# A change to a kernel

A Trainium2 kernel in raw Bass. Each change is traced through the code before it is run; then its result is given, and at the end why.

## The inputs

From the reference program:

~~~python
D_MODEL = 1024
BATCH = 1
SEQ = 256
DEPTH = 2
CTX_LEN = 256
GRID_W = 64
RET_HEADS = 4
RET_DK = 128
RET_DV = 128
RET_W = RET_HEADS * RET_DV
RET_CHUNK = 128
NA_HEADS = 8
NA_DH = 64
NA_W = NA_HEADS * NA_DH
NA_WIN_ROWS = 8
NA_WIN_COLS = 16
NA_ROW_BLOCK = 8
GQA_HEADS = 8
GQA_KV_HEADS = 2
GQA_DH = 64
GQA_W = GQA_HEADS * GQA_DH
GQA_KV_W = GQA_KV_HEADS * GQA_DH
Q_BLOCK = 128
ROPE_THETA = 10000.0
EPS = 1e-6
N_BRANCH = 3
IN_SPLITS = (RET_W, RET_W, RET_W, RET_W, NA_W, NA_W, NA_W, NA_W, GQA_W, GQA_KV_W, GQA_KV_W, GQA_W, N_BRANCH * D_MODEL)
IN_COLS = 4 * RET_W + 4 * NA_W + 2 * GQA_W + 2 * GQA_KV_W + N_BRANCH * D_MODEL
N_MIXERS = 2
N_A = (DEPTH + 1) // 2
N_B = DEPTH // 2
D_FF = 2816
LRU_WIDTH = D_MODEL
LRU_HEADS = 16
LRU_HEAD_DIM = LRU_WIDTH // LRU_HEADS
LRU_C = 8.0
CONV_WIDTH = 4
SG_WIDTH = D_MODEL
SG_HEADS = 8
SG_HEAD_DIM = SG_WIDTH // SG_HEADS
CHUNK = 128
NORM_EPS = 1e-6
_drawn_inputs = setup_inputs
def setup_inputs(seed=0):
    out = dict(first_inputs(seed))
    for name, value in second_inputs(seed + 1).items():
        if name != "x":
            out[name + "_2"] = value
    return out
def setup_inputs(seed=0):
    import zlib
    import numpy as np
    out = dict(_drawn_inputs(seed))
    spreads = {}
    factors = {'norm_w': 2.894,
     'ret_gn_w': 5.487,
     'na_rpb': 8.0,
     'q_norm_w': 8.0,
     'k_norm_w': 8.0,
     'rec_gate_a_b_2': 60.81,
     'rec_gate_x_b_2': 32.919,
     'sg_v_norm_2': 3.601}
    for name, (base, spread) in spreads.items():
        noise = np.random.default_rng([zlib.crc32(name.encode()), seed]).standard_normal(out[name].shape)
        drawn = base * np.exp(spread * noise) if base else spread * noise
        out[name] = jnp.asarray(drawn.astype(out[name].dtype))
    for name, factor in factors.items():
        out[name] = (out[name] * factor).astype(out[name].dtype)
    return out
~~~

## The kernel

This version passes the check below. Parts that the changes do not touch are left out, as marked.

~~~python
from contextlib import ExitStack
import numpy as np
import concourse.bass as bass
from concourse import mybir
F32 = mybir.dt.float32
F32R = mybir.dt.float32r
ALU = mybir.AluOpType
ACT = mybir.ActivationFunctionType
AX_X = mybir.AxisListType.X
P = 128
D = 1024
KC = D // P
SEQ = 256
BOTH = 2 * SEQ
DEPTH = 2
GRID_W = 64
NA_HEADS = 8
DH = 64
D_FF = 2816
FC = D_FF // P
EPS = 1e-6
RAW = 6
# ... lines 23 to 37 stand in the diff
        ada = [("ada", *section, k) for section in ADA_BESIDE for k in range(KC)] if layer == 0 else []
        slots = list(ADA_SLOTS) if layer == 0 else [0] * len(ADA_SLOTS)
        def beside(tile):
            count = slots.pop(0)
            found = [tile] + ada[:count]
            del ada[:count]
            return found
        for c in range(4):
            for n, name in enumerate(("nk", "nv", "nq", "ng")):
                out.append((name, layer, c))
# ... lines 48 to 50 left out
        for q in range(4):
            out += beside(("mg", layer, KC + 2 * q)) + beside(("mg", layer, KC + 2 * q + 1))
            out.append(("w_na_o", layer, q))
        out += beside(("gk", layer, 0)) + beside(("gv", layer, 0))
        for c in range(4):
            out += [("gq", layer, c), ("gg", layer, c)]
            for q in {0: [], 1: [0], 2: [1], 3: [2, 3]}[c]:
# ... lines 58 to 64 stand in the diff
            for i in range(FC - 1):
                ffn += [("ffn_g", layer, f, i + 1), ("ffn_u", layer, f, i + 1), ("ffn_o", layer, f, i)]
            out += ffn + [("ffn_o", layer, f, FC - 1)]
            if f == 0 and layer == 0:
# ... lines 69 to 74 left out
TILES = tile_order()
NT = len(TILES)
SPLIT_TILES = [t for t, tile in enumerate(TILES) if tile[0] != "ada"]
SPLIT_NO = {t: n for n, t in enumerate(SPLIT_TILES)}
NS = len(SPLIT_TILES)
# ... lines 80 to 83 left out
def lay_out_weights(a):
    out = np.empty((NT, P, D), np.float32)
    gqa_rows = np.concatenate(GQA_COLS)
    for t, (kind, layer, *which) in enumerate(TILES):
        n = which[0]
        cols = slice(P * n, P * n + P)
        if kind == "ada":
            out[t] = a["ada_w"][layer][P * which[1]:P * which[1] + P, D * n:D * n + D]
        elif kind in ("gq", "gg"):
            out[t] = column_tile(a["w_in"][layer], IN_AT[kind] + GQA_COLS[n])
        elif kind in IN_AT:
# ... lines 95 to 97 left out
        elif kind in ("w_na_o", "w_ret_o"):
# ... lines 99 to 101 left out
        elif kind in ("ffn_g", "ffn_u"):
# ... lines 103 to 166 left out
def lay_out_bias(rpb):
    pad = np.pad(rpb, ((0, 0), (0, 0), (0, 0), (GRID_W - 16, GRID_W - 16)))
    shifted = np.stack([pad[..., GRID_W - 1 - q:2 * GRID_W - 1 - q] for q in range(GRID_W)], axis=3)
# ... lines 170 to 172 left out
class Step:
    def __init__(self, kind, n, rows=None, m_spread=None, spread=None, chunks=None, first=None, last=None,
# ... lines 175 to 179 left out
                 t_use=None, t_uses=None, tile=None, turn=None, u=None, up=None, what=None):
        self.kind, self.n = kind, n
        self.rows, self.m_spread, self.spread = rows, m_spread, spread
        self.chunks, self.first, self.last, self.units, self.how = chunks, first, last, units, how
        self.add_n, self.at, self.b, self.base = add_n, at, b, base
        self.before, self.bias, self.blocks, self.bn_at = before, bias, blocks, bn_at
        self.br, self.branch, self.c, self.cols = br, branch, c, cols
        self.dc, self.evac, self.f, self.first_half = dc, evac, f, first_half
        self.g, self.gate, self.h, self.half_n = g, gate, h, half_n
        self.hp, self.j, self.job, self.k = hp, j, job, k
        self.key_at, self.keys, self.layer, self.live = key_at, keys, layer, live
        self.m, self.m_n, self.mixer, self.norm = m, m_n, mixer, norm
        self.o_use, self.outs, self.part, self.s_use = o_use, outs, part, s_use
        self.slot, self.src, self.t = slot, src, t
        self.t_use, self.t_uses, self.tile, self.turn = t_use, t_uses, tile, turn
        self.u, self.up, self.what = u, up, what
class Schedule:
    def __init__(self):
# ... lines 198 to 201 left out
        self.split_n = AHEAD
# ... lines 203 to 208 left out
    def count(self, kind):
        n = self.counts.get(kind, 0)
        self.counts[kind] = n + 1
        return n
# ... lines 213 to 216 left out
    def add(self, kind, **fields):
        step = Step(kind=kind, n=self.count(kind), **fields)
        self.steps.append(step)
        return step
    def add_after_split(self, kind, **fields):
        step = Step(kind=kind, n=self.count(kind), **fields)
        self.lagged.append(step)
        return step
    def flush(self):
        self.steps += self.lagged
# ... lines 227 to 234 stand in the diff
            if self.background:
                self.background.pop(0)()
    def drain(self):
        if self.background:
            self.flush()
        while self.background:
            self.fill()
    def later(self, parts, add_step):
        self.due.append([parts, add_step])
    def turn_due(self):
        while self.due:
            self.due.pop(0)[1]()
    def part_done(self):
        for entry in self.due:
            entry[0] -= 1
        while self.due and self.due[0][0] <= 0:
            self.due.pop(0)[1]()
    def product(self, what, src, n, blocks=KC, parts=(3, 3, 2), **fields):
        kind = TILES[self.tile][0]
        assert kind == what, (kind, what, self.tile)
        first_half = blocks < KC and self.half == 0
        job = Step(kind="job", n=self.use("G"), tile=self.tile, src=src, cols=n, blocks=blocks, what=what,
                   first_half=first_half, half_n=self.count("half") if first_half else None, **fields)
# ... lines 258 to 260 left out
        self.flush()
        at = 0
# ... lines 263 to 272 left out
def schedule_layer(s, layer, h_norm):
# ... lines 274 to 334 left out
        after = dict(zip(units, units[1:] + [None]))
# ... lines 336 to 364 left out
        g.bias = s.add("bias", g=g)
# ... lines 366 to 371 left out
    ada = [(section, k) for section in ADA_BESIDE for k in range(KC)] if layer == 0 else []
    slots = list(ADA_SLOTS) if ada else [0] * len(ADA_SLOTS)
    def ada_tiles():
        count = slots.pop(0)
# ... lines 376 to 394 left out
        for dc in (2 * q, 2 * q + 1):
# ... lines 396 to 401 left out
        for i, dc in enumerate((2 * q, 2 * q + 1)):
# ... lines 403 to 413 left out
    def norm_job(name, g, what, n):
# ... lines 415 to 423 left out
        def rotate(st):
            rot = s.add("rotate", norm=st, g=g, what=what, m=s.use("M"))
# ... lines 426 to 448 left out
    s.drain()
    norm = new_norm(s, live if layer == 0 else SEQ)
    for dc in range(KC):
# ... lines 452 to 457 stand in the diff
def ada_tile(s, section, k):
# ... lines 459 to 464 stand in the diff
    if k == KC - 1:
        done = s.section
        done.tile = s.tile - 1
        s.add("ada_rows", u=done)
        def turn():
            done.m = s.use("M")
            s.add("ada_turn", u=done)
        s.later(2, turn)
def new_norm(s, cols, how=None, weight=None):
    return Step("norm", s.count("norm"), cols=cols, how=how, layer=weight, units=[], chunks=[])
def rms(s, norm):
    s.flush()
    norm_mean(s, norm)
    norm_spread(s, norm)
def norm_mean(s, norm):
    norm.m, norm.rows = s.use("M"), s.count("rows")
    s.add("norm_mean", norm=norm)
def norm_spread(s, norm):
    norm.m_spread = s.use("M")
    s.add("norm_spread", norm=norm)
def square(s, norm, k, chunks, up, after_split=False):
    add = s.add_after_split if after_split else s.add
    last = k + chunks == KC
    i = len(norm.units)
    st = add("square", norm=norm, k=k, blocks=chunks, up=up, first=i == 0, last=last, slot=i % 2,
             before=norm.units[i - 2] if i >= 3 else None,
             add_n=s.count("sq_add") if i and not last else None)
    norm.units.append(st)
def follow(s, norm, q, ups, after_split=False):
    if norm.how == "h":
        for k in (2 * q, 2 * q + 1):
            add = s.add_after_split if after_split else s.add
            norm.chunks.append(add("split_x", norm=norm, k=k, up=ups[k], h=s.count("h")))
    square(s, norm, 2 * q, 2, ups[2 * q + 1], after_split)
def normed(s, norm, k):
    split = norm.how == "ada"
# ... lines 501 to 509 stand in the diff
    s.add("prescale", norm=norm, k=k)
def build_schedule():
    s = Schedule()
    norm = new_norm(s, BOTH)
    for k in range(KC):
# ... lines 515 to 529 stand in the diff
    for layer in range(DEPTH):
        norm.how, norm.layer = "ada", layer
        if layer:
            s.add("ada_scale", layer=layer)
            rms(s, norm)
        for k in range(KC):
# ... lines 536 to 543 stand in the diff
    rms(s, norm)
    before, norm = norm, new_norm(s, SEQ, "h", ("ffn1_norm", 0))
    for q in range(KC // 2):
        ups = [normed(s, before, k) for k in (2 * q, 2 * q + 1)]
        follow(s, norm, q, [None] * (2 * q) + ups)
    for layer in range(DEPTH):
        norm = schedule_ffn(s, norm, "h", ("mix_norm", layer))
        mixer = schedule_recurrent if layer == 0 else schedule_spatial
        norm = mixer(s, norm, ("ffn2_norm", layer))
        norm = schedule_ffn(s, norm, *((("h", ("ffn1_norm", 1))) if layer == 0 else ("out", ("final_norm", 0))))
# ... lines 554 to 559 left out
def schedule_ffn(s, norm, how, weight):
    norm.m, norm.rows = s.use("M"), s.count("rows")
    norm.m_spread = s.use("M")
    ffn = s.add("ffn", t=s.tile, norm=norm, job=s.uses["G"], s_use=s.uses["S"])
    s.tile += 3 * FC
    s.split_n += 3 * FC
    after = new_norm(s, SEQ, how, weight)
# ... lines 567 to 634 left out
    norm = new_norm(s, SEQ, "h", weight)
# ... lines 636 to 646 left out
def block_kernel(nc, weights, params, consts, tokens, rpb, gate_a, gate_x, spatial, spatial_b, out):
# ... lines 648 to 650 left out
    with ctx:
        def sb(name, shape, dt=F32, stack=None):
            return (stack or ctx).enter_context(nc.sbuf_tensor(name, shape, dt))
        def sem(name):
            return ctx.enter_context(nc.semaphore(name))
# ... lines 656 to 661 left out
        h_hi = sb("h_hi", [P, KC, BOTH], F32R)
        h_lo = sb("h_lo", [P, KC, BOTH], F32R)
        par = sb("par", [P, NPARAM])
        con = sb("con", [P, NCONST])
        c_silu = sb("c_silu", [P, KC, 32])
        ada = sb("ada", [P, DEPTH, 24, 2])
        ada_a = sb("ada_a", [P, KC, 2])
# ... lines 669 to 676 left out
        rstd = sb("rstd", [P, BOTH])
        scaled = sb("scaled", [P, 2, BOTH])
# ... lines 679 to 690 left out
        bias = hb("bias", [P, 2, 2, 6 * GRID_W])
# ... lines 692 to 716 left out
        ada_rows = [merge_tanh[:, 0, :], bias[:, :, :, :].rearrange("p a b c -> p (a b c)")[:, 0:BOTH]]
# ... lines 718 to 752 left out
        bank = [ctx.enter_context(nc.psum_tensor(f"bank{i}", [P, 512], F32)) for i in range(8)]
        G, S, T, O, M = bank[0:2], bank[2:4], bank[4:6], bank[6], bank[7]
        raw_landed = [sem(f"raw_landed{i}") for i in range(RAW)]
# ... lines 756 to 768 left out
        m_free = sem("m_free")
        par_landed = sem("par_landed")
        con_landed = sem("con_landed")
        tok_landed = [sem(f"tok_landed{i}") for i in range(4)]
# ... lines 773 to 780 stand in the diff
        squared = sem("squared")
        sq_added = sem("sq_added")
        rstd_rows = sem("rstd_rows")
        f_ready = sem("f_ready")
        h_hi_ready = sem("h_hi_ready")
        h_lo_ready = sem("h_lo_ready")
        renormed = sem("renormed")
        a_ready = sem("a_ready")
# ... lines 789 to 847 left out
        def residual_ready(up, k):
            if up.kind == "tokens":
                return tok_landed[up.n], 16
            if up.kind in ("gated_residual", "plain_residual"):
                return evacuated(up.job)
            if up.kind == "normed":
                return renormed, k + 1
# ... lines 855 to 864 stand in the diff
        def rstd_of(norm):
            return scaled[:, 1, 0:SEQ] if norm.how == "v" else rstd[:, 0:norm.cols]
        def g_buf(g, which):
            if which == "q":
# ... lines 869 to 880 left out
        def gated_out(st):
            return (m_free, st.m + 1) if st.g.branch == "ret" else (o_free, st.g.o_use + 1)
        def key_blocks(u):
            return range(u.key_at // P, u.key_at // P + u.keys // P)
        Q_SCALE = {"na": DH ** -0.5, "ret": 1.0}
        K_SCALE = {"na": 1.0, "ret": float(np.float32(P) ** np.float32(-0.5))}
        DECAY = 3 * P
        ffn_bank = [M, T[0], T[1], O]
# ... lines 889 to 893 left out
        def _(sp):
# ... lines 895 to 899 left out
            with sp.Fori(0, full - 1) as r:
                for i in range(RAW):
                    sp.wait_ge(tile_used, r * RAW + (i + 1))
                    sp.dma_start(raw[:, i, :], weights[r * RAW + (RAW + i), :, :]).then_inc(raw_landed[i], 16)
            for t in range(full * RAW, NT):
                sp.wait_ge(tile_used, t - RAW + 1)
                sp.dma_start(raw[:, t % RAW, :], weights[t, :, :]).then_inc(raw_landed[t % RAW], 16)
# ... lines 907 to 912 left out
        def _(pool):
# ... lines 914 to 917 left out
            def bias_step(st):
# ... lines 919 to 922 left out
                pool.dma_start(bias[:, slot, :, :], rpb[g.layer, g.c]).then_inc(bias_landed[slot], 16)
                pool.wait_ge(con_landed, 16)
# ... lines 925 to 944 left out
            def rotate_step(st):
                pool.wait_ge(m_free, st.norm.spread.m + 1)
                pool.tensor_tensor(head_rows[:, st.n % 2, 0:SEQ], head_out[:, st.n % 2, 0:SEQ], C_("cos"), ALU.mult)\
                    .then_inc(cos_ready, 1)
            def merge_step(st):
# ... lines 950 to 953 left out
                pool.tensor_tensor(v, v, branch_sum[:, st.dc % 2, 0:st.cols], ALU.add).then_inc(added, 1)
            def row_rstd_of(m, n):
                pool.wait_ge(m_free, m + 1)
# ... lines 957 to 971 left out
            def ffn_step(st):
# ... lines 973 to 975 left out
                pool.wait_ge(m_free, st.norm.m_spread + 1)
                def scale_silu(i, r=None):
# ... lines 978 to 980 left out
                    pool.tensor_tensor(v, v, rstd[:, 0:SEQ], ALU.mult).then_inc(silu_scaled, 1)
# ... lines 982 to 990 left out
            def mixer_parameters(st):
                if st.n % 2:
                    return
                pool.wait_ge(h_lo_ready, st.norm.chunks[KC - 1].h + 1)
# ... lines 995 to 1024 left out
            for st in steps:
                if st.kind == "scores" and st.u.bias:
# ... lines 1027 to 1030 left out
        def _(act):
# ... lines 1032 to 1034 left out
            act.dma_start(con[:, :], consts).then_inc(con_landed, 16)
# ... lines 1036 to 1042 left out
            nc.scalar.activation(lam[:, 1, :], lam[:, 0, :], ACT.Exp, scale=-1.0).then_inc(set_up_act, 1)
            act.wait_ge(set_up_act, 5)
            act.wait_ge(set_up_dve, 1)
            nc.scalar.activation(lam[:, 0, :], lam[:, 1, :], ACT.Ln, bias=lam[:, 2, 0:1]).then_inc(set_up_act, 1)
            last = {"gate": None, "decay": None}
            def split_step(st):
                split(st.t, None)
            def ada_rows_step(st):
                u = st.u
                if u.n:
# ... lines 1053 to 1059 stand in the diff
                    return
                base, landed = (0, 0) if r is None else (r * (3 * ROUND), r * (16 * 3 * ROUND // RAW))
                act.wait_ge(raw_landed[t % RAW], landed + 16 * (t // RAW + 1))
                n = SPLIT_NO[t]
                if n >= SPLIT:
                    act.wait_ge(tile_used, base + (SPLIT_TILES[n - SPLIT] + 1))
                nc.scalar.activation(w_hi[:, n % SPLIT, :], raw[:, t % RAW, :], ACT.Copy).then_inc(hi_ready, 1)
            def square_step(st):
# ... lines 1068 to 1071 left out
                src = sg_v[:, st.k:st.k + n, :] if st.norm.how == "v" else x[:, st.k:st.k + n, 0:c]
                nc.scalar.activation(square_of(st).rearrange("p (a b) -> p a b", a=n), src, ACT.Square)\
                    .then_inc(squared, 1)
            def split_x_step(st):
                act.wait_ge(*residual_ready(st.up, st.k))
                nc.scalar.activation(h_hi[:, st.k, 0:SEQ], x[:, st.k, 0:SEQ], ACT.Copy, scale=norm_weight(st.norm, st.k))\
                    .then_inc(h_hi_ready, 1)
            def normed_step(st):
                norm, k = st.norm, st.k
                if norm.how == "out":
                    act.wait_ge(t_full, st.t_use + 1)
                    nc.scalar.activation(rows_out[:, :, P * k:P * k + P],
                                         T[st.t_use % 2][:, 0:SEQ].rearrange("p (t d) -> p t d", t=2), ACT.Copy)\
                        .then_inc(t_free[st.t_use % 2], 1)
                if norm.how != "ada":
                    return
                act.wait_ge(prescaled, KC * norm.layer + k + 1)
                act.wait_ge(a_ready, 2 * norm.layer + 2)
# ... lines 1090 to 1102 stand in the diff
                act.wait_ge(*complete(st.job))
                dst = g_buf(g, "q" if st.what == "query" else "k")
                scale = (Q_SCALE if st.what == "query" else K_SCALE)[g.branch]
                nc.scalar.activation(dst[:, 0, 0:n], G[st.job.n % 2][:, 0:n], ACT.Copy, scale=scale)\
                    .then_inc(qk_hi, 1)
            def rotate_step(st):
                dst, n = g_buf(st.g, "k" if st.what == "key" else "q"), st.norm.cols
                act.wait_ge(rot_sum, st.n + 1)
                nc.scalar.activation(dst[:, 0, 0:n], head_out[:, st.n % 2, 0:n], ACT.Copy).then_inc(rot_hi, 1)
            def value_rows_step(st):
                act.wait_ge(*complete(st.job))
                nc.scalar.activation(stage[:, :], G[st.job.n % 2][:, :], ACT.Copy).then_inc(g_free[st.job.n % 2], 1)
            def gate_step(st):
# ... lines 1116 to 1119 left out
                nc.scalar.activation(half_tanh[:, 0:st.cols], G[st.job.n % 2][:, 0:st.cols], ACT.Tanh, scale=0.5)\
                    .then_inc(th_ready, 1)
            def merge_gate_step(st):
# ... lines 1123 to 1125 left out
                nc.scalar.activation(merge_tanh[:, st.slot, 0:st.cols], G[st.job.n % 2][:, 0:st.cols], ACT.Tanh,
                                     scale=0.5).then_inc(g_free[st.job.n % 2], 1)
# ... lines 1128 to 1133 left out
            def scores_step(st):
                u = st.u
                for hp in range(2):
                    act.wait_ge(max_ready, 2 * u.n + hp + 1)
                    use, i = u.s_use + hp, stat(u, hp)
                    nc.scalar.activation(probs[:, hp, 0:u.keys], S[use % 2][:, 0:u.keys], ACT.Exp,
                                         bias=row_stat[:, 0, i:i + 1], accum_out=row_stat[:, 1, i:i + 1])\
# ... lines 1141 to 1153 left out
            def decay_step(st):
# ... lines 1155 to 1158 left out
                if st.n == 0:
                    act.wait_ge(con_landed, 16)
# ... lines 1161 to 1166 left out
                nc.scalar.activation(decay_s[:, 0, :], abs_dif[:, :], ACT.Exp, scale=lg(0, f)).then_inc(decay_exp, 1)
                nc.scalar.activation(decay_s[:, 1, :], abs_dif[:, :], ACT.Exp, scale=lg(0, b)).then_inc(decay_exp, 1)
# ... lines 1169 to 1181 left out
            def ffn_step(st):
# ... lines 1183 to 1187 left out
                def hid(i, r=None):
                    cnt = 0 if r is None else r * ROUND
                    act.wait_ge(hid_ready, cnt + (FC * f + i + 1))
                    nc.scalar.activation(hid_hi[:, i % 2, :], hidden[:, i % 2, :], ACT.Copy).then_inc(hid_hi_ready, 1)
# ... lines 1192 to 1218 left out
            def rec_decay_step(st):
                act.wait_ge(gates_ready, st.c + 1)
                act.wait_ge(set_up_dve, 9)
                scale = lam[:, 0, st.c:st.c + 1]
                nc.scalar.activation(th[:, st.c, :], g_a[:, st.c, :], ACT.Tanh, scale=scale).then_inc(decays, 1)
                act.wait_ge(decays, 2 * st.c + 1)
                nc.scalar.activation(g_a[:, st.c, :], g_a[:, st.c, :], ACT.Exp, scale=scale).then_inc(decays, 1)
            def rec_root_step(st):
                act.wait_ge(root_in, st.n + 1)
                nc.scalar.activation(th[:, st.c, :], th[:, st.c, :], ACT.Sqrt, scale=-1.0).then_inc(root_out, 1)
# ... lines 1229 to 1232 left out
            def mix_split(c, n):
                act.wait_ge(mix_ready, n + 1)
                nc.scalar.activation(mix_hi[:, c, :], mix_t[:, n % 2, :], ACT.Copy).then_inc(mix_hi_ready, 1)
# ... lines 1236 to 1243 left out
            def sg_turn_step(st):
                act.wait_ge(t_full, st.t_use + 1)
                nc.scalar.activation(sg_vt[:, st.c % 2, :], T[st.t_use % 2][:, 0:SEQ], ACT.Copy)\
                    .then_inc(t_free[st.t_use % 2], 1)
# ... lines 1248 to 1261 left out
        def _(dve):
# ... lines 1263 to 1276 left out
            def split(t, r=None):
# ... lines 1278 to 1281 left out
                dve.tensor_tensor(w_lo[:, t % RAW, :], raw[:, t % RAW, :], w_hi[:, SPLIT_NO[t] % SPLIT, :].bitcast(F32),
                                  ALU.subtract).then_inc(lo_ready, 1)
            def square_step(st):
                if st.first or st.last or not adds_on_dve(st):
                    return
                dve.wait_ge(squared, st.n + 1)
                n = st.blocks * st.norm.cols
                if st.add_n:
# ... lines 1290 to 1298 stand in the diff
                dve.wait_ge(m_full, u.m + 1)
                dve.wait_ge(par_landed, 16)
                b = par[:, at:at + KC].rearrange("p (h c) -> p h c", h=2).unsqueeze(3).to_broadcast([P, 2, 4, 2])
                dst = ada[:, u.layer, KC * u.c:KC * u.c + KC, :].rearrange("p (h c) j -> p h c j", h=2)
                sums = M[:, :].rearrange("p (c q h z) -> p q h c z", c=4, q=2, h=2)
                dve.tensor_tensor(dst, sums[:, 0, :, :, 0:2], b, ALU.add).then_inc(ada_part, 1)
                dve.wait_ge(ada_part, u.n + 1)
                dve.tensor_tensor(dst, sums[:, 1, :, :, 0:2], dst, ALU.add).then_inc(m_free, 1)
# ... lines 1307 to 1309 left out
            def ada_scale_step(st):
                at = PARAM_AT["norm_w"] + KC * st.layer
                dve.wait_ge(m_free, ada_m[st.layer])
                for j in range(2):
                    dve.scalar_tensor_tensor(out=ada_a[:, :, j], in0=ada[:, st.layer, KC:2 * KC, j], scalar=1.0,
                                             in1=par[:, at:at + KC], op0=ALU.add, op1=ALU.mult).then_inc(a_ready, 1)
# ... lines 1316 to 1318 left out
            def norm_spread_step(st):
                norm = st.norm
                dve.wait_ge(m_full, norm.m_spread + 1)
                dve.tensor_copy(rstd_of(norm), M[:, 0:norm.cols]).then_inc(m_free, 1)
            def mean_rows_of(m, rows, n):
# ... lines 1324 to 1326 left out
                dve.tensor_scalar(row_mean[:, 0:n], M[:, 0:n], EPS, None, ALU.add).then_inc(m_free, 1)
            def split_x_step(st):
# ... lines 1329 to 1331 left out
                dve.scalar_tensor_tensor(out=h_lo[:, k, 0:SEQ], in0=x[:, k, 0:SEQ], scalar=norm_weight(st.norm, k),
                                         in1=h_hi[:, k, 0:SEQ].bitcast(F32), op0=ALU.mult, op1=ALU.subtract)\
                    .then_inc(h_lo_ready, 1)
            def scaled_product(st, dst, norm=None):
                if norm is not None:
                    dve.wait_ge(m_free, norm.m_spread + 1)
                dve.wait_ge(*complete(st.job))
                dve.tensor_tensor(dst, G[st.job.n % 2][:, 0:SEQ], rstd[:, 0:SEQ], ALU.mult)\
# ... lines 1340 to 1346 left out
            def normed_step(st):
                norm, k, c = st.norm, st.k, st.norm.cols
                if norm.how == "ada":
                    ada_normed(st)
                    return
                if k == 0:
                    dve.wait_ge(m_free, norm.m_spread + 1)
                if norm.how == "out":
                    if k >= 2:
                        dve.wait_ge(t_full, st.t_use - 1)
                    dve.scalar_tensor_tensor(out=scaled[:, k % 2, 0:c], in0=x[:, k, 0:c], scalar=norm_weight(norm, k),
                                             in1=rstd[:, 0:c], op0=ALU.mult, op1=ALU.mult).then_inc(f_ready, 1)
                    return
                elif norm.how == "residual":
                    dve.scalar_tensor_tensor(out=x[:, k, 0:SEQ], in0=x[:, k, 0:SEQ], scalar=norm_weight(norm, k),
                                             in1=rstd[:, 0:SEQ], op0=ALU.mult, op1=ALU.mult).then_inc(renormed, 1)
                    return
                else:
                    dve.scalar_tensor_tensor(out=sg_v[:, k, :], in0=sg_v[:, k, :], scalar=norm_weight(norm, k),
# ... lines 1366 to 1384 stand in the diff
            def gate_step(st):
                th_count[0] += 1
                dve.wait_ge(th_ready, th_count[0])
# ... lines 1388 to 1394 left out
            def merge_step(st):
# ... lines 1396 to 1400 left out
                dst = m[:, st.dc, 0:c] if st.br == 0 else branch_sum[:, st.dc % 2, 0:c]
                dve.scalar_tensor_tensor(out=dst, in0=merge_tanh[:, st.dc % 2, 0:c], scalar=1.0,
                                         in1=G[st.job.n % 2][:, 0:c], op0=ALU.add, op1=ALU.mult)\
                    .then_inc(g_free[st.job.n % 2], 1)
                if st.br == 2:
                    dve.wait_ge(m_hi_ready, st.m_n + 1)
                    dve.scalar_tensor_tensor(out=m_lo[:, st.dc, 0:c], in0=m[:, st.dc, 0:c], scalar=0.5,
                                             in1=m_hi[:, st.dc, 0:c].bitcast(F32), op0=ALU.mult,
                                             op1=ALU.subtract).then_inc(m_lo_ready, 1)
# ... lines 1410 to 1423 left out
            def evacuate_step(st):
# ... lines 1425 to 1427 left out
                scale = (Q_SCALE if st.what == "query" else K_SCALE)[g.branch]
# ... lines 1429 to 1431 left out
            def scores_step(st):
                u = st.u
                banks = [S[(u.s_use + hp) % 2] for hp in range(2)]
                if u.bias:
                    dve.wait_ge(bias_ready, u.g.bias.n + 1)
# ... lines 1437 to 1460 left out
            def turn_out_step(st):
# ... lines 1462 to 1470 left out
                scale = gn_half[:, 4 * g.layer + g.c:4 * g.layer + g.c + 1] if g.branch == "ret" else 0.5
# ... lines 1472 to 1477 left out
                dve.tensor_tensor(o_lo[o][:, g.c, 0:g.live], gated[:, 0:g.live],
                                  o_hi[o][:, g.c, 0:g.live].bitcast(F32), ALU.subtract).then_inc(o_lo_ready, 1)
# ... lines 1480 to 1506 left out
            def head_spread_step(st):
# ... lines 1508 to 1512 left out
                dve.scalar_tensor_tensor(out=head_out[:, norm.n % 2, 0:n], in0=head_rows[:, norm.n % 2, 0:n], scalar=w,
                                         in1=M[:, 0:n], op0=ALU.mult, op1=ALU.mult).then_inc(m_free, 1)
            def rotate_step(st):
# ... lines 1516 to 1518 left out
                dve.tensor_tensor(head_sq[:, 0:SEQ], M[:, 0:SEQ], C_("sin"), ALU.mult).then_inc(m_free, 1)
                dve.wait_ge(cos_ready, st.n + 1)
                dve.wait_ge(m_free, st.m + 1)
# ... lines 1522 to 1527 left out
            def ffn_step(st):
# ... lines 1529 to 1544 left out
                def low(i, r=None):
                    cnt = 0 if r is None else r * ROUND
                    dve.wait_ge(hid_hi_ready, cnt + (FC * f + i + 1))
                    dve.tensor_tensor(hid_lo[:, i % 2, :], hidden[:, i % 2, :], hid_hi[:, i % 2, :].bitcast(F32),
                                      ALU.subtract).then_inc(hid_lo_ready, 1)
# ... lines 1550 to 1561 left out
                dve.wait_ge(m_free, st.norm.m_spread + 1)
# ... lines 1563 to 1659 left out
        def _(pe):
# ... lines 1661 to 1667 left out
            def product_step(st):
# ... lines 1669 to 1677 left out
                for i in range(st.at, st.at + st.part):
                    if job.src == "h":
                        if job.norm:
                            pe.wait_ge(h_lo_ready, job.norm.chunks[i].h + 1)
# ... lines 1682 to 1687 left out
                    elif job.src == "mix":
# ... lines 1689 to 1698 left out
            def ada_tile_step(st):
                u, k = st.u, st.k
                if k == 0:
                    pe.wait_ge(set_up_act, 2)
                    if u.t_use >= 2:
                        pe.wait_ge(t_free[u.t_use % 2], u.t_use // 2)
                pe.wait_ge(raw_landed[st.tile % RAW], 16 * (st.tile // RAW + 1))
                for j in range(2):
                    strip = 32 * (2 * (k % 2) + j)
                    ins = nc.tensor.matmul(T[u.t_use % 2][strip:strip + 32, :], c_silu[:, k, :],
                                           raw[:, st.tile % RAW, 512 * j:512 * j + 512], start=(k < 2),
                                           stop=(k >= KC - 2), skip_group_check=True)
                    if j == 0 and k == KC - 1:
                        ins.then_inc(t_full, 1)
# ... lines 1713 to 1730 stand in the diff
            def norm_mean(norm):
                c, halves = norm.cols, norm.units[0].blocks
                pe.wait_ge(sq_added, norm.units[-2].add_n + 1)
                pe.wait_ge(squared, norm.units[-1].n + 1)
                squares = [v[:, c * j:c * j + c] for v in (sum_sq, square_of(norm.units[-1])) for j in range(halves)]
                if norm.m:
                    pe.wait_ge(m_free, norm.m)
                for b in range(c // P):
                    for v in squares:
                        ins = nc.tensor.matmul(M[:, b:b + 1], v[:, P * b:P * b + P], C_("ones"),
                                               start=v is squares[0], stop=v is squares[-1])
                ins.then_inc(m_full, 1)
            def norm_spread(norm):
                pe.wait_ge(rstd_rows, norm.rows + 1)
                pe.wait_ge(m_free, norm.m_spread)
                for b in range(norm.cols // P):
                    ins = nc.tensor.matmul(M[:, P * b:P * b + P], row_rstd[:, b:b + 1].to_broadcast([P, P]), ident,
                                           start=True, stop=True)
                ins.then_inc(m_full, 1)
            def normed_step(st):
                if st.norm.how != "out":
                    return
                pe.wait_ge(f_ready, st.f + 1)
                pe.wait_ge(t_free[st.t_use % 2], st.t_use // 2)
                for b in range(2):
                    ins = nc.tensor.transpose(T[st.t_use % 2][:, P * b:P * b + P],
                                              scaled[:, st.k % 2, P * b:P * b + P], ident)
                ins.then_inc(t_full, 1)
            def value_turn_step(st):
                pe.wait_ge(*evacuated(st.evac.job))
                pe.wait_ge(m_free, st.m)
# ... lines 1762 to 1793 left out
            def values_step(st):
                u = st.u
                g = u.g.kv if u.g.branch == "gqa" else u.g
                for hp in range(2):
                    pe.wait_ge(*t_out(u.t_use + hp))
                if u.first and u.g.o_use:
                    pe.wait_ge(o_free, u.g.o_use)
                pe.wait_ge(m_free, g.v_turn.m + 1)
# ... lines 1802 to 1810 left out
            def turn_out_step(st):
# ... lines 1812 to 1815 left out
                pe.wait_ge(m_free, st.m)
# ... lines 1817 to 1830 left out
            def ret_out_step(st):
                g = st.g
                pe.wait_ge(*s_out(g.last_scores.s_use))
                pe.wait_ge(m_free, g.v_turn.m + 1)
# ... lines 1835 to 1843 left out
            def head_norm_step(st):
                pe.wait_ge(*evacuated(st.job))
                pe.wait_ge(m_free, st.m)
# ... lines 1847 to 1850 left out
            def head_spread_step(st):
                pe.wait_ge(rstd_rows, st.norm.rows + 1)
                pe.wait_ge(m_free, st.m)
# ... lines 1854 to 1858 left out
            def rotate_step(st):
                pe.wait_ge(m_free, st.norm.spread.m + 1)
                pe.wait_ge(m_free, st.m)
                nc.tensor.matmul(M[:, 0:SEQ], C_("swap"), head_out[:, st.n % 2, 0:SEQ], start=True, stop=True)\
                    .then_inc(m_full, 1)
            def ffn_step(st):
                f, t0, norm = st.n, st.t, st.norm
                def up(i, which, r=None, first=False):
# ... lines 1867 to 1875 left out
                    for k in range(KC):
                        if first:
                            pe.wait_ge(h_lo_ready, norm.chunks[k].h + 1)
# ... lines 1879 to 1923 left out
            def sg_turn_step(st):
                pe.wait_ge(v_normed, st.c + 1)
                pe.wait_ge(t_free[st.t_use % 2], st.t_use // 2)
# ... lines 1927 to 1930 left out
            def sg_mix_step(st):
                pe.wait_ge(*t_out(st.turn.t_use))
# ... lines 1933 to 1946 left out
def kernel(**inputs):
# ... lines 1948 to 1963 left out
    args = [nc.dram_tensor(f"in_{n}", v.shape, F32, kind="ExternalInput").ap() for n, v in arrays.items()]
    args.append(nc.dram_tensor("out", (SEQ, D), F32, kind="ExternalOutput").ap())
# ... lines 1966 to 1968 left out
~~~

## The check

Each version is built for the chip and then run in the instruction-level simulator with its race detector on. The run must end, and the outputs must be finite and agree with the reference within bounds. A version can fail by a data race, a semaphore race, a deadlock, NaN or inf, wrong values, a read of memory that it has not written, or a refusal by the build. The simulator fills memory that was never written with NaN and refuses most reads of bytes that still belong to an earlier tile.

## Change 1, to the kernel above

~~~diff
--- before.py
+++ after.py
@@ -23,15 +23,15 @@
 SPLIT = 4
 ROUND = 4
 AHEAD = 3
-REACH = 4
 IN_AT = dict(zip(
     "rq rk rv rg nq nk nv ng gq gk gv gg mg".split(),
     np.cumsum([0, 512, 512, 512, 512, 512, 512, 512, 512, 512, 128, 128, 512]).tolist(),
 ))
 GQA_COLS = [np.r_[DH * c:DH * c + DH, DH * (c + 4):DH * (c + 4) + DH] for c in range(4)]
 ADA_FIRST = [(0, 1), (0, 0)]
-ADA_BESIDE = [(0, 2), (1, 0), (1, 1), (1, 2)]
-ADA_SLOTS = [0] * 4 + [1] * 12 + [2] * 10
+ADA_BESIDE = [(0, 2), (1, 0), (1, 1)]
+ADA_LAST = (1, 2)
+ADA_SLOTS = [0] * 4 + [2, 0] * 9 + [2, 2, 2, 0]
 def tile_order():
     out = [("ada", layer, section, k) for layer, section in ADA_FIRST for k in range(KC)]
     for layer in range(DEPTH):
@@ -58,7 +58,10 @@
                 out += [("mg", layer, 2 * q), ("mg", layer, 2 * q + 1), ("w_ret_o", layer, q)]
         for q in range(4):
             out += [("mg", layer, 2 * KC + 2 * q), ("mg", layer, 2 * KC + 2 * q + 1), ("w_gqa_o", layer, q)]
-        out += [("w_out", layer, n) for n in range(KC)]
+        for n in range(KC):
+            out.append(("w_out", layer, n))
+            if layer == 0 and n % 2:
+                out += [("ada", *ADA_LAST, k) for k in (n - 1, n)]
     for layer in range(DEPTH):
         for f in (0, 1):
             ffn = [("ffn_g", layer, f, 0), ("ffn_u", layer, f, 0)]
@@ -227,8 +230,12 @@
         self.lagged = []
     def split_ahead(self, t):
         done = t - sum(tile[0] == "ada" for tile in TILES[:t])
-        while self.split_n < min(NS, done + AHEAD + 1) and SPLIT_TILES[self.split_n] <= t + REACH:
-            self.add("split", t=SPLIT_TILES[self.split_n])
+        while self.split_n < min(NS, done + AHEAD + 1):
+            n = SPLIT_TILES[self.split_n]
+            since = sum(tile[0] != "ada" for tile in TILES[max(n - RAW + 1, 0):t])
+            if n >= RAW and not since and self.split_n > done:
+                break
+            self.add("split", t=n)
             self.split_n += 1
     def fill(self, slots=1):
         for _ in range(slots):
@@ -452,6 +459,9 @@
         job = s.product("w_out", n=live, src="m", norm=None)
         up = s.add("gated_residual", job=job, dc=dc, layer=layer, cols=live)
         square(s, norm, dc, 1, up, after_split=True)
+        if layer == 0 and dc % 2:
+            for k in (dc - 1, dc):
+                ada_tile(s, ADA_LAST, k)
     if layer == 0:
         norm.cols = BOTH
     return norm
@@ -459,6 +469,7 @@
     if k == 0:
         s.section = Step("section", s.count("section"), layer=section[0], c=section[1], t_use=s.use("T"))
     if section not in ADA_FIRST:
+        s.flush()
         s.split_ahead(s.tile)
     s.add("ada_tile", tile=s.tile, u=s.section, k=k)
     s.tile += 1
@@ -501,9 +512,7 @@
     st = s.add("normed", norm=norm, k=k, f=s.count("f") if norm.how == "out" else None,
                h=s.count("h") if split else None, t_use=s.use("T") if norm.how == "out" else None)
     if split:
-        on_act = norm.layer > 0 or k % 2 == 0
-        st.how = "act" if on_act else "dve"
-        st.at = s.count("shift_act" if on_act else "shift_dve")
+        st.at = s.count("shift") if norm.layer else None
     norm.chunks.append(st)
     return st
 def prescale(s, norm, k):
@@ -515,15 +524,15 @@
         square(s, norm, k, 1, Step("tokens", k // 2))
     for k in range(KC):
         ada_tile(s, ADA_FIRST[0], k)
+        if k == 3:
+            norm_mean(s, norm)
+        if k == 5:
+            norm_spread(s, norm)
     for k in range(KC):
         ada_tile(s, ADA_FIRST[1], k)
         if k == 1:
             s.turn_due()
             s.add("ada_scale", layer=0)
-        if k == 3:
-            norm_mean(s, norm)
-        if k == 5:
-            norm_spread(s, norm)
             for i in range(KC):
                 prescale(s, norm, i)
     s.turn_due()
@@ -536,8 +545,8 @@
             if layer:
                 for i in range(3 * k if k < 1 else k + 2, min(k + 3, KC)):
                     prescale(s, norm, i)
-            elif k in (0, 3, 5):
-                s.add("split", t=SPLIT_TILES[(0, 3, 5).index(k)])
+            elif k in (0, 3, 6):
+                s.add("split", t=SPLIT_TILES[(0, 3, 6).index(k)])
             normed(s, norm, k)
         norm = schedule_layer(s, layer, norm)
     norm.how, norm.layer = "residual", ("final_norm_w", 0)
@@ -773,8 +782,7 @@
         c_zero = sem("c_zero")
         ada_part = sem("ada_part")
         prescaled = sem("prescaled")
-        shift_act = sem("shift_act")
-        shift_dve = sem("shift_dve")
+        shifted = sem("shifted")
         set_up_dve = sem("set_up_dve")
         set_up_act = sem("set_up_act")
         set_up_pool = sem("set_up_pool")
@@ -855,10 +863,10 @@
             if up.kind == "sg_gelu":
                 return v_rows, up.c + 1
             return ffn_added, up.n + 1
+        def rows_of(u):
+            return ada_rows[0 if (u.layer, u.c) in ADA_FIRST + [ADA_LAST] else 1]
         def adds_on_dve(st):
             return st.norm.n == 0
-        def shifted(st):
-            return m[:, st.k, :] if st.how == "act" else scaled[:, st.at % 2, :]
         def square_of(st):
             n = st.blocks * st.norm.cols
             return sum_sq[:, 0:n] if st.first else square[:, st.slot, 0:n]
@@ -1053,7 +1061,7 @@
                     act.wait_ge(m_full, last["section"].m + 1)
                 last["section"] = u
                 act.wait_ge(tile_used, u.tile + 1)
-                nc.scalar.activation(ada_rows[u.n >= len(ADA_FIRST)], T[u.t_use % 2][:, :], ACT.Copy)\
+                nc.scalar.activation(rows_of(u), T[u.t_use % 2][:, :], ACT.Copy)\
                     .then_inc(t_free[u.t_use % 2], 1)
             def split(t, r):
                 if r is None and t >= NT:
@@ -1090,13 +1098,16 @@
                 act.wait_ge(m_free, shift_turn[norm.layer].m + 1)
                 for j in range(2):
                     at = slice(SEQ * j, SEQ * j + SEQ)
-                    ins = nc.scalar.activation((m if st.how == "act" else h_hi)[:, k, at], m[:, k, at], ACT.Identity,
-                                               bias=ada[:, norm.layer, k, j:j + 1], scale=ada_a[:, k, j:j + 1])
-                if st.how == "dve":
+                    if norm.layer:
+                        ins = nc.scalar.activation(m[:, k, at], m[:, k, at], ACT.Identity,
+                                                   bias=ada[:, 1, k, j:j + 1], scale=ada_a[:, k, j:j + 1])
+                    else:
+                        ins = nc.scalar.activation(h_hi[:, k, at], m[:, k, at], ACT.Identity, bias=ada[:, 0, k, j:j + 1])
+                if norm.layer == 0:
                     ins.then_inc(h_hi_ready, 1)
                     return
-                ins.then_inc(shift_act, 1)
-                act.wait_ge(shift_act, st.at + 1)
+                ins.then_inc(shifted, 1)
+                act.wait_ge(shifted, st.at + 1)
                 nc.scalar.activation(h_hi[:, k, :], m[:, k, :], ACT.Copy).then_inc(h_hi_ready, 1)
             def evacuate_step(st):
                 g, n = st.g, st.job.cols
@@ -1290,9 +1301,19 @@
                     dve.wait_ge(sq_added, st.add_n)
                 dve.tensor_tensor(sum_sq[:, 0:n], sum_sq[:, 0:n], square_of(st), ALU.add).then_inc(sq_added, 1)
             def prescale_step(st):
-                if st.k == 0:
-                    dve.wait_ge(m_free, st.norm.m_spread + 1)
-                dve.tensor_tensor(m[:, st.k, :], x[:, st.k, :], rstd[:, :], ALU.mult).then_inc(prescaled, 1)
+                norm, k = st.norm, st.k
+                if k == 0:
+                    dve.wait_ge(m_free, norm.m_spread + 1)
+                    if norm.layer == 0:
+                        dve.wait_ge(a_ready, 2)
+                if norm.layer:
+                    dve.tensor_tensor(m[:, k, :], x[:, k, :], rstd[:, :], ALU.mult).then_inc(prescaled, 1)
+                    return
+                for j in range(2):
+                    at = slice(SEQ * j, SEQ * j + SEQ)
+                    ins = dve.scalar_tensor_tensor(out=m[:, k, at], in0=x[:, k, at], scalar=ada_a[:, k, j:j + 1],
+                                                   in1=rstd[:, at], op0=ALU.mult, op1=ALU.mult)
+                ins.then_inc(prescaled, 1)
             def ada_turn_step(st):
                 u = st.u
                 at = PARAM_AT["ada_b"] + 24 * u.layer + KC * u.c
@@ -1366,19 +1387,16 @@
                                              in1=rstd_of(norm), op0=ALU.mult, op1=ALU.mult).then_inc(v_normed, 1)
             def ada_normed(st):
                 k, layer = st.k, st.norm.layer
-                if st.how == "dve":
-                    if k == 1:
-                        dve.wait_ge(a_ready, 2 * layer + 2)
-                        dve.wait_ge(prescaled, KC * layer + KC)
-                    for j in range(2):
-                        at = slice(SEQ * j, SEQ * j + SEQ)
-                        ins = dve.tensor_scalar(shifted(st)[:, at], m[:, k, at], ada_a[:, k, j:j + 1],
-                                                ada[:, layer, k, j:j + 1], ALU.mult, ALU.add)
-                    ins.then_inc(shift_dve, 1)
-                    dve.wait_ge(shift_dve, st.at + 1)
                 dve.wait_ge(h_hi_ready, st.h + 1)
-                dve.tensor_tensor(h_lo[:, k, :], shifted(st), h_hi[:, k, :].bitcast(F32), ALU.subtract)\
-                    .then_inc(h_lo_ready, 1)
+                if layer:
+                    dve.tensor_tensor(h_lo[:, k, :], m[:, k, :], h_hi[:, k, :].bitcast(F32), ALU.subtract)\
+                        .then_inc(h_lo_ready, 1)
+                    return
+                for j in range(2):
+                    at = slice(SEQ * j, SEQ * j + SEQ)
+                    ins = dve.scalar_tensor_tensor(out=h_lo[:, k, at], in0=m[:, k, at], scalar=ada[:, 0, k, j:j + 1],
+                                                   in1=h_hi[:, k, at].bitcast(F32), op0=ALU.add, op1=ALU.subtract)
+                ins.then_inc(h_lo_ready, 1)
             def value_turn_step(st):
                 dve.wait_ge(m_full, st.m + 1)
                 dve.tensor_copy(g_buf(st.g, "v"), M[:, :].rearrange("p (t d) -> p t d", t=4)).then_inc(m_free, 1)
@@ -1713,18 +1731,18 @@
                 ins.then_inc(tile_used, 1)
             def ada_turn_step(st):
                 u = st.u
-                if u.n == 0:
-                    pe.wait_ge(con_landed, 16)
                 pe.wait_ge(*t_out(u.t_use))
                 pe.wait_ge(m_free, u.m)
                 for c in range(4):
-                    ins = nc.tensor.transpose(M[:, P * c:P * c + P], ada_rows[u.n >= len(ADA_FIRST)][:, P * c:P * c + P],
+                    ins = nc.tensor.transpose(M[:, P * c:P * c + P], rows_of(u)[:, P * c:P * c + P],
                                               ident)
                 ins.then_inc(m_full, 1)
             m_waited, mix_waited = [0], [0]
             def m_base(job):
                 return 0 if job.tile < TILES.index(("w_out", 1, 0)) else KC
             def norm_mean_step(st):
+                if st.norm.n == 0:
+                    pe.wait_ge(con_landed, 16)
                 norm_mean(st.norm)
             def norm_spread_step(st):
                 norm_spread(st.norm)
~~~

### Trace

1. The diff, hunk by hunk.
 - Constants: `REACH` goes. Section (1,2) leaves `ADA_BESIDE` and becomes `ADA_LAST`. `ADA_SLOTS` changes.
 - `tile_order`: two ada tiles follow every odd layer-0 `w_out`.
 - `split_ahead`: a new stop rule.
 - `schedule_layer` and `ada_tile`: matching ada steps, plus a flush.
 - `normed`: `how` goes, and `at` counts layer 1 only.
 - `build_schedule`: mean and spread move into the first section, prescales to k == 1 of the second, and the third early split to k = 6.
 - Semaphore `shifted` replaces two semaphores and a helper; `rows_of` picks the row buffer.
 - ACT `normed_step`, DVE `prescale_step` and `ada_normed` are rewritten.
 - The PE `con_landed` wait moves to `norm_mean_step`.

2. Tile totals. The slots sum to 9·2 + 3·2 = 24 = 3 sections × 8. There are 4+18+4 = 26 entries, as before (4+12+10). Four pairs of `ADA_LAST` add 8, so 32 tiles remain beside layer 0. NT and every tile number after layer 0 stay the same, so the `Fori` and ROUND offsets hold. In `w_out`, k = (n-1, n) matches (dc-1, dc).

3. Can `split_ahead` leave a product without its split? The break needs `self.split_n > done`, so split number `done`, which is the product's own tile, is always added.

4. Can ACT block on a tile that PE cannot reach? A split of tile n needs `raw_landed`, hence tile n-6 used. The rule demands a non-ada tile in [n-5, t), so tile n-6 precedes a product already in the steps.
 - Call the first layer-0 `w_out` 0; the order is w0 w1 a a w4 w5 a a w8 w9 a a w12 w13 a a, then layer 1 at 16.
 - At t=0: tile 4 has range [-1,0) and is allowed; tile 5 has [0,0) and breaks.
 - At t=1: tile 5 sees w0; tile 8 has [3,1) and breaks.
 - At t=4: tile 8 has [3,4), ada only, and its number exceeds `done`, so it breaks.
 - At t=5: tile 8 sees w4 and tile 9 sees w4; tile 12 has [7,5) and breaks.
 - At t=13: tiles 16 and 17 see w12; at t=14: tile 18 sees w13; tile 19 breaks until the product of 17.
 - `w_hi` reuse waits on split n-4, at most product done-1, also already in the steps. No cycle arises here.

5. FFN entry uses `s.split_n += 3 * FC`, which needs the lead to be exactly 3. Layer 1's closing `w_out` has no ada near it. At its last tile t, n = t+3 has range [t-2, t), all products, so the lead is full.

6. Closely spaced ada: slots 22, 23 and 24 give two tiles each. Taking slots 16-23 as the mg pairs and 24-25 as gk, gv, the order is mg0, a, a, mg3, a, a, w_na_o 6, gk 7, a, a, gv 10. At t=3 tile 6 has [1,3), ada only, and breaks; at t=4 it sees mg3. Tile 10 is admitted at t=7, where [5,7) holds tile 6. Each split comes before its product.

7. Does a section's hold on a T bank block other T users? The first ada tile still falls on slot index 4, and the last moves from 25 to 24. A section's span in the stretch stays inside the stretch used before. (0,2) completes at index 10 instead of 11, so the bias-buffer copy comes one slot earlier. The steps for the remaining bias readers are partly left out, so no fault can be shown there.

8. `ADA_LAST` writes `ada_rows[0]` = `merge_tanh[:, 0, :]`. Is DVE's last read (dc 6, branch 2) over? The flush places the squares of dc 0 and 1 on ACT ahead of the ada steps. Those wait on `evacuated(up.job)` for residuals that depend on the `w_out` products, which take m finished by those merges. ACT then also waits `tile_used` for the last ada tile. The next writer is layer 1's merge gate, whose product comes after the transpose in PE order. The Trainium skill's TensorE page has MATMULs start and complete in program order, so the read is over by then.

9. The turn of (1,2). `s.later(2, turn)` fires in layer 1's first product parts, after rms has taken its M uses; `use("M")` is taken when the turn fires, so counts follow step order. Could `ada_scale` for layer 1 wait on this later turn through `ada_m`? The definition is left out. However, layer 0's `ada_scale` already precedes the (0,2) turn, so `ada_m` cannot be the last turn of its layer. The values are gate values, needed only at layer 1's `w_out`.

10. Startup M order: mean m=0, spread m=1, turn (0,1) m=2, turn (0,0) m=3. Mean skips its wait because `norm.m` is 0; spread waits `m_free` 1, the turn 2. The second `ada_rows` waits `m_full` ≥ 3, met by turn (0,1), which `turn_due` places at k == 1. `C_("ones")` and `ident` are first read by PE at mean and spread, behind the new `con_landed` wait for norm 0. `par_landed` is still waited in DVE's `ada_turn_step`.

11. Prescale in layer 0 reads `ada_a` and `rstd`, both written by DVE. Is a same-engine read left bare? `dve.wait_ge(a_ready, 2)` and `m_free` ≥ m_spread+1 precede it at k=0. The token data is ordered through the squares and the mean. All operands are SBUF, with a [P,1] pointer scalar, which the engine accepts.

12. ACT computes h_hi = m + bias, waiting `prescaled` k+1, `a_ready` 2 and `m_free` past the shift turn. Dropping the scale is right because m already holds x·ada_a·rstd. The increment sits on the second half only; the ScalarE queue is strict FIFO, but the first half needs completion too. The prior dve path put `h_hi_ready` on the second of the same two writes, so this form is not new.

13. DVE h_lo = (m + bias) - h_hi waits `h_hi_ready`, which transitively covers its own writes of m and `ada`. The h_lo increment is likewise on the second half, as the removed code did with `shift_dve`. Later writes of m by merges follow DVE's wait for the last h_hi, so ACT's reads are over.

14. Layer 1 takes the former ACT path: m shifted in place, `shifted` at+1 with at = 0..7, then h_hi. Only layer 1 increments `shifted`, so the counts agree. `prescaled` gets 8 from layer 0, matching `KC * norm.layer`. No printed use of `st.how` or `shifted(st)` remains.

15. Early splits take tiles 16, 17 and 18, needing `tile_used` 11 to 13, all from ada tiles already issued. Nothing circular appears.

16. Weighing: no fault follows from the printed lines. The riskiest new access is `ADA_LAST` in `merge_tanh`, closed by `act.wait_ge(tile_used, u.tile + 1)` behind the w_out products and flushed squares. Remaining doubt rests on left-out waits around the bias buffer and `ada_m`. The forecast is that the version should pass.

Verdict before the run: it passes the check (chance of passing: 82 in 100).

### Result

The version passed the check. It also gave the right result on a Trainium2 chip.

## Why change 1 passed

A near version failed with a data race:

~~~text
RaceCondition: Single-core race (core 0)
READ(con) without proper synchronization with prior op WRITE(con) that updates con_landed to 16, but this READ only waited on con_landed >= 0. The prior op is SDMA packets on HWDGE queue of Activation (qActDynamicHW) engines 0,1,2,3,4,5,6,7,8,9,10,11,12,13,14,15 (#3 on engine 0).
Prior Instruction I-674 : ACT DMACopy out=[dt.float32@con_set:[[1219, 128], [1, 1219]]] in=[dt.float32@in_consts_set:[[1219, 128], [1, 1219]]] queue=qActDynamicHW mode=Copy oob_is_err=True cce_op=AluOpType.bypass single_packet=False ant_dge_precooked=True  update:S[con_landed]+=16
[cut]
~~~

From that version to this one:

~~~diff
--- before.py
+++ after.py
@@ -864,4 +864,6 @@
                 return v_rows, up.c + 1
             return ffn_added, up.n + 1
+        def rows_of(u):
+            return ada_rows[0 if (u.layer, u.c) in ADA_FIRST + [ADA_LAST] else 1]
         def adds_on_dve(st):
             return st.norm.n == 0
@@ -1060,5 +1062,5 @@
                 last["section"] = u
                 act.wait_ge(tile_used, u.tile + 1)
-                nc.scalar.activation(ada_rows[u.n >= len(ADA_FIRST)], T[u.t_use % 2][:, :], ACT.Copy)\
+                nc.scalar.activation(rows_of(u), T[u.t_use % 2][:, :], ACT.Copy)\
                     .then_inc(t_free[u.t_use % 2], 1)
             def split(t, r):
@@ -1730,10 +1732,8 @@
             def ada_turn_step(st):
                 u = st.u
-                if u.n == 0:
-                    pe.wait_ge(con_landed, 16)
                 pe.wait_ge(*t_out(u.t_use))
                 pe.wait_ge(m_free, u.m)
                 for c in range(4):
-                    ins = nc.tensor.transpose(M[:, P * c:P * c + P], ada_rows[u.n >= len(ADA_FIRST)][:, P * c:P * c + P],
+                    ins = nc.tensor.transpose(M[:, P * c:P * c + P], rows_of(u)[:, P * c:P * c + P],
                                               ident)
                 ins.then_inc(m_full, 1)
@@ -1742,4 +1742,6 @@
                 return 0 if job.tile < TILES.index(("w_out", 1, 0)) else KC
             def norm_mean_step(st):
+                if st.norm.n == 0:
+                    pe.wait_ge(con_landed, 16)
                 norm_mean(st.norm)
             def norm_spread_step(st):
~~~

The easiest break is the early mean. The change moves `norm_mean(s, norm)` to `if k == 3:` of the first ada section, and `norm_spread` to k == 5. The first `ada_turn` is queued only after k == KC - 1, so PE now reads the constants `C_("ones")` and `ident` before it.

The near version differs in two ways. Its row buffer is chosen by `u.n`, which the message does not touch. Its only relevant `pe.wait_ge(con_landed, 16)` stands under `if u.n == 0:` in `ada_turn_step`, after the mean. The message reports a READ of `con` that "only waited on con_landed >= 0" against the ACT queue's DMA that "updates con_landed to 16". Its printed part does not name the reader; likely it is the mean's matmul with `C_("ones")`.

This version puts the wait under `if st.norm.n == 0:` in `norm_mean_step`. The token norm is the first `new_norm`, so n is 0. PE passes the wait before the mean, and the later spread and turns follow on the same queue.

The deciding rule is the message's; the Trainium skill's DMA page agrees that data has landed only once the full completion increment has arrived. This version was right on the chip; no chip run of the near version is shown.

The trace in hindsight. The forecast was right. Step 10 decided it: it names "the new `con_landed` wait for norm 0" ahead of the first reads at mean and spread, which is the line the near version lacks.

Recounted steps: none is false. The counts hold: 24 + 8 = 32 ada tiles, 26 slots, M uses 0 to 3, and `tile_used` 11 to 13 for tiles 16 to 18.

Step 16 ranked the `merge_tanh` write as the riskiest access, while the near run broke at `con`.

Steps 6, 7 and 9 rested in part on left-out lines: the slot positions, the bias readers and `ada_m`. The passing run settles those doubts for the simulator, and the chip run gave right values.

To carry over. When a step moves ahead of another on one engine, check whether a wait that only the later step carried (here `con_landed` in `ada_turn_step`) also covered the moved step's constants.
